# A change to a kernel

A Trainium2 kernel in Tile for eight cores. Each change is traced through the code before it is run; then its result is given, and at the end why.

## The inputs

From the reference program:

~~~python
D_MODEL = 1024
BATCH = 1
SEQ = 1024
DEPTH = 2
N_MIXERS = 2
RMS_EPS = 1e-6
SB_HEADS = 8
SB_HEAD_DIM = D_MODEL // SB_HEADS
SB_WIDTH = SB_HEADS * SB_HEAD_DIM
Q_BLOCK = 128
HG_HEAD_K = 128
HG_HEADS = D_MODEL // HG_HEAD_K
HG_HEAD_V = D_MODEL // HG_HEADS
HG_KEY_WIDTH = HG_HEADS * HG_HEAD_K
HG_VALUE_WIDTH = HG_HEADS * HG_HEAD_V
CHUNK = 64
kernel_name = "hybrid_stickbreaking_hgrn2_trunk"
_drawn_inputs = setup_float32
def setup_float32(seed: int = 0) -> dict:
    key = jax.random.key(0)
    ks = jax.random.split(key, 12)
    n_a = (DEPTH + 1) // 2
    n_b = DEPTH // 2
    def normal(k, shape, scale):
        return jax.random.normal(k, shape, jnp.float32) * scale
    return {
        "x": normal(ks[0], (BATCH, SEQ, D_MODEL), 1.0),
        "sb_norm": 1.0 + normal(ks[1], (n_a, D_MODEL), 0.02),
        "sb_w_in": normal(ks[2], (n_a, D_MODEL, 4 * SB_WIDTH), D_MODEL ** -0.5),
        "sb_q_gain": 1.0 + normal(ks[3], (n_a, SB_HEAD_DIM), 0.02),
        "sb_k_gain": 1.0 + normal(ks[4], (n_a, SB_HEAD_DIM), 0.02),
        "sb_w_out": normal(ks[5], (n_a, SB_WIDTH, D_MODEL), SB_WIDTH ** -0.5),
        "hg_norm": 1.0 + normal(ks[6], (n_b, D_MODEL), 0.02),
        "hg_w_in": normal(ks[7], (n_b, D_MODEL, 2 * HG_KEY_WIDTH + 2 * HG_VALUE_WIDTH), D_MODEL ** -0.5),
        "hg_o_gain": 1.0 + normal(ks[8], (n_b, HG_HEAD_V), 0.02),
        "hg_w_out": normal(ks[9], (n_b, HG_VALUE_WIDTH, D_MODEL), HG_VALUE_WIDTH ** -0.5),
        "hg_lb_logits": normal(ks[10], (DEPTH, HG_KEY_WIDTH), 0.1),
    }
def setup_float32(seed=0):
    import zlib
    import numpy as np
    out = dict(_drawn_inputs(seed))
    spreads = {}
    factors = {'sb_norm': 4.118,
     'sb_q_gain': 8.0,
     'sb_k_gain': 8.0,
     'hg_norm': 3.879,
     'hg_o_gain': 5.51,
     'hg_lb_logits': 8.0}
    for name, (base, spread) in spreads.items():
        noise = np.random.default_rng([zlib.crc32(name.encode()), seed]).standard_normal(out[name].shape)
        drawn = base * np.exp(spread * noise) if base else spread * noise
        out[name] = __import__('jax').numpy.asarray(drawn.astype(out[name].dtype))
    for name, factor in factors.items():
        out[name] = (out[name] * factor).astype(out[name].dtype)
    return out
def setup_inputs():
    return {k: jnp.asarray(v).astype(jnp.bfloat16) for k, v in setup_float32(0).items()}
~~~

## The kernel

This version passes the check below.

~~~python
import contextlib
import numpy as np
import ml_dtypes
import concourse.bass as bass
from concourse import mybir
BF = mybir.dt.bfloat16
F32 = mybir.dt.float32
F16 = mybir.dt.float16
U16 = mybir.dt.uint16
ALU = mybir.AluOpType
AF = mybir.ActivationFunctionType
NPBF = ml_dtypes.bfloat16
EPS = 1e-6
SEQ = 1024
LEVELS = (1, 2, 4, 8, 16, 32, 64)
PIECES = ((0, 2), (2, 2), (4, 2), (6, 1), (7, 1))
def input_shard_spec():
    eight = ("core_a", "core_b", "hbm")
    return {
        "sb_w_out": (None, None, eight),
        "hg_w_out": (None, None, eight),
        "hg_lb_logits": (None, eight),
    }
def level_masks():
    m = np.zeros((128, len(LEVELS), 64), np.float32)
    s = np.arange(128)
    for li, b in enumerate(LEVELS):
        odd = np.concatenate([np.arange(o, o + b) for o in range(b, 128, 2 * b)])
        m[:, li, :] = (s[:, None] // b + 1 == odd[None, :] // b) & ((s[:, None] // b) % 2 == 0)
    return m.reshape(128, -1)
def weave(streams):
    begun, done, live = {}, {}, []
    waiting = dict(streams)
    while waiting or live:
        for name in list(waiting):
            gen, start = waiting[name]
            t = start(done, begun)
            if t is not None:
                begun[name] = t
                live.append([t, name, gen])
                del waiting[name]
        live.sort(key=lambda e: e[0])
        e = live[0]
        try:
            e[0] += next(e[2])
        except StopIteration:
            done[e[1]] = e[0]
            live.remove(e)
def kernel(tc, ins, outs):
    nc = tc.nc
    out = outs[0]
    pe, act, dve, pool, sp = nc.tensor, nc.scalar, nc.vector, nc.gpsimd, nc.sync
    with contextlib.ExitStack() as st:
        cst = st.enter_context(tc.sbuf_pool(name="cst", bufs=1))
        big = st.enter_context(tc.sbuf_pool(name="big", bufs=1))
        wk = st.enter_context(tc.sbuf_pool(name="wk", bufs=2))
        pZ = st.enter_context(tc.psum_pool(name="pZ", bufs=1))
        pT = st.enter_context(tc.psum_pool(name="pT", bufs=1))
        pO = st.enter_context(tc.psum_pool(name="pO", bufs=1))
        pX = st.enter_context(tc.psum_pool(name="pX", bufs=3))
        pY = st.enter_context(tc.psum_pool(name="pY", bufs=2))
        def const(name, arr, eng, dt):
            t = cst.tile(list(arr.shape), dt, name=name)
            eng.dma_start(out=t[:], in_=nc.inline_tensor(arr, name="tab_" + name)[:])
            return t
        pid = sp.partition_id()
        x = ins["x"][0]
        xt = [big.tile([128, 1024], BF, name="xt%d" % b, tag="xt%d" % (b % 6)) for b in range(8)]
        eye = np.eye(128, dtype=np.float32)
        IB = const("IB", eye.astype(NPBF), sp, BF)
        G = cst.tile([32, 128], BF, name="G")
        dve.memset(G[:], 0.0)
        act.dma_start(out=G[0:8, :], in_=ins["sb_norm"][0].rearrange("(k p) -> k p", p=128))
        act.dma_start(out=G[8:16, :], in_=ins["hg_norm"][0].rearrange("(k p) -> k p", p=128))
        act.dma_start(out=G[16:17, :], in_=ins["sb_q_gain"][:, :])
        act.dma_start(out=G[17:18, :], in_=ins["sb_k_gain"][:, :])
        act.dma_start(out=G[18:19, :], in_=ins["hg_o_gain"][:, :])
        act.dma_start(out=G[19:21, :], in_=ins["hg_lb_logits"][:, :])
        sp.dma_start(out=xt[0][:], in_=x[0:128, :])
        W1r = big.tile([128, 8, 4, 128], BF, name="W1r", tag="Wr")
        w1v = ins["sb_w_in"][0].rearrange("(k p) (j c) -> p k j c", p=128, j=4)
        for k in range(8):
            sp.dma_start(out=W1r[:, k], in_=w1v[:, k, :, bass.ds(pid * 128, 128)])
        for b in range(1, 8):
            sp.dma_start(out=xt[b][:], in_=x[b * 128:b * 128 + 128, :])
        neg = np.where(np.arange(128)[None, :] >= np.arange(128)[:, None], -1e30, 0.0)
        NEG = const("NEG", neg.astype(np.float32).astype(NPBF), sp, BF)
        xc = big.tile([128, 8, 128], BF, name="xc")
        sp.dma_start(out=xc[:], in_=x.rearrange("(b p) d -> p b d", p=128)[:, :, bass.ds(pid * 128, 128)])
        Wo1 = big.tile([128, 8, 128], BF, name="Wo1")
        sp.dma_start(out=Wo1[:], in_=ins["sb_w_out"][0].rearrange("(k p) c -> p k c", p=128))
        W2r = big.tile([128, 8, 4, 128], BF, name="W2r", tag="Wr")
        w2v = ins["hg_w_in"][0].rearrange("(k p) (j c) -> p k j c", p=128, j=4)
        for k in range(8):
            sp.dma_start(out=W2r[:, k], in_=w2v[:, k, :, bass.ds(pid * 128, 128)])
        LM = const("LM", level_masks().astype(NPBF), sp, BF)
        Wo2 = big.tile([128, 8, 128], BF, name="Wo2")
        sp.dma_start(out=Wo2[:], in_=ins["hg_w_out"][0].rearrange("(k p) c -> p k c", p=128))
        mh = cst.tile([128, 8], F32, name="mh")
        dve.memset(mh[:], -0.5)
        onesb = cst.tile([128, 1], BF, name="onesb")
        dve.memset(onesb[:], 1.0)
        ones32 = cst.tile([128, 128], F32, name="ones32")
        dve.memset(ones32[:], 1.0)
        oga = [big.tile([128, 8, n * 128], BF, name="oga%d" % p) for p, (_, n) in enumerate(PIECES)]
        u2a = [big.tile([128, 8, n * 130], U16, name="u2a%d" % p) for p, (_, n) in enumerate(PIECES)]
        o2a = [big.tile([128, 8, n * 128], BF, name="o2a%d" % p) for p, (_, n) in enumerate(PIECES)]
        oua = [big.tile([128, 8, n * 128], BF, name="oua%d" % p) for p, (_, n) in enumerate(PIECES)]
        msg = [big.tile([128, n * 130], U16, name="msg%d" % p) for p, (_, n) in enumerate(PIECES)]
        cc = st.enter_context(tc.collective(
            replica_groups=[list(range(8))], sems=4 * len(PIECES),
            shared_outs=[t[:] for t in oga + u2a + o2a + oua]))
        semq = list(cc.sems)
        def gather(dst, src):
            s = semq.pop(0)
            inc = cc.remote_dma_broadcast_einops(dst, src, remote_sem=s, repeat="R p f -> S p R f")
            cc.wait_inc(s, inc, acquire=[dst])
        def rstd(ss, n, cols, tag):
            m = wk.tile([128, cols], F32, name="rm" + tag)
            dve.tensor_scalar(m[:], ss, 1.0 / n, EPS, ALU.mult, ALU.add)
            r = wk.tile([128, cols], F32, name="rr" + tag)
            pool.tensor_tensor(r[:], m[:], mh[:, 0:cols], ALU.pow)
            return r
        I16 = cst.tile([128, 128], F16, name="I16")
        dve.tensor_copy(I16[:], IB[:])
        I32 = cst.tile([128, 128], F32, name="I32")
        act.copy(I32[:], IB[:])
        pgn = pT.tile([128, 32], BF, name="pgn", tag="T")
        pe.transpose(pgn[:], G[:], IB[0:32, 0:32])
        gf = cst.tile([128, 32], F32, name="gf")
        dve.tensor_copy(gf[:], pgn[:])
        ld = cst.tile([128, 2], F32, name="ld")
        dve.tensor_tensor(ld[:, 0:1], gf[:, 20:21], gf[:, 19:20], ALU.subtract)
        dve.tensor_tensor(ld[:, 1:2], gf[:, 19:20], gf[:, 20:21], ALU.subtract)
        lb = cst.tile([128, 2], F32, name="lb")
        act.activation(lb[:], ld[:], AF.Sigmoid)
        W1 = big.tile([128, 8, 512], F16, name="W1")
        W2 = big.tile([128, 8, 512], F16, name="W2")
        def scale_w(dst, src, g0):
            for k in range(8):
                dve.tensor_scalar(dst[:, k, :], src[:, k].rearrange("p j c -> p (j c)"),
                                  gf[:, g0 + k:g0 + k + 1], None, ALU.mult)
        xT = [big.tile([128, 8, 128], BF, name="xT%d" % b) for b in range(8)]
        rx = {}
        qT = big.tile([128, SEQ], F16, name="qT")
        kT = big.tile([128, SEQ], F16, name="kT")
        V = big.tile([128, 8, 128], BF, name="V")
        scale = 128.0 ** -0.5
        def prep(b):
            px = pX.tile([128, 8, 128], BF, name="px", tag="X")
            for k in range(8):
                pe.transpose(px[:, k, :], xt[b][:, k * 128:(k + 1) * 128], IB[:])
            dve.tensor_copy(xT[b][:, 0:4, :], px[:, 0:4, :])
            act.copy(xT[b][:, 4:8, :], px[:, 4:8, :])
            jx = wk.tile([128, 1024], BF, name="jx")
            ssx = wk.tile([128, 1], F32, name="ssx")
            act.activation(jx[:], xt[b][:], AF.Square, accum_out=ssx[:])
            m = wk.tile([128, 1], F32, name="rmx")
            dve.tensor_scalar(m[:], ssx[:], 1.0 / 1024, EPS, ALU.mult, ALU.add)
            rx[b] = big.tile([128, 1], F32, name="rx%d" % b)
            pool.tensor_tensor(rx[b][:], m[:], mh[:, 0:1], ALU.pow)
        silg = {}
        def proj1(b):
            pj = pX.tile([128, 512], F32, name="pj", tag="X")
            for k in range(8):
                pe.matmul(pj[:], lhsT=xT[b][:, k, :], rhs=W1[:, k, :], start=k == 0, stop=k == 7)
            yield 0.9
            r = rx[b]
            ssq = wk.tile([128, 2], F32, name="ssq")
            jk = wk.tile([128, 256], BF, name="jk")
            for i in range(2):
                act.activation(jk[:, i * 128:i * 128 + 128], pj[:, i * 128:i * 128 + 128], AF.Square,
                               scale=r[:], accum_out=ssq[:, i:i + 1])
            qk = wk.tile([128, 256], F16, name="qk")
            dve.tensor_scalar(qk[:], pj[:, 0:256], r[:], None, ALU.mult)
            sg = wk.tile([128, 128], F16, name="sg")
            act.activation(sg[:], pj[:, 384:512], AF.Sigmoid, scale=r[:])
            act.activation(V[:, b, :], pj[:, 256:384], AF.Copy, scale=r[:])
            rq = rstd(ssq[:], 128, 2, "q")
            yield 0.7
            silg[b] = big.tile([128, 128], F16, name="silg%d" % b)
            dve.scalar_tensor_tensor(silg[b][:], pj[:, 384:512], r[:], sg[:], ALU.mult, ALU.mult)
            dg = wk.tile([128, 2, 128], F16, name="dg")
            pt = pY.tile([128, 2, 128], F32, name="pt", tag="Y")
            for i in range(2):
                dve.tensor_scalar(dg[:, i, :], I16[:], rq[:, i:i + 1], None, ALU.mult)
                pe.matmul(pt[:, i, :], lhsT=qk[:, i * 128:i * 128 + 128], rhs=dg[:, i, :], start=True, stop=True)
            sl = slice(b * 128, b * 128 + 128)
            act.activation(qT[:, sl], pt[:, 0, :], AF.Copy, scale=gf[:, 16:17])
            dve.tensor_scalar(kT[:, sl], pt[:, 1, :], gf[:, 17:18], None, ALU.mult)
            yield 0.4
        def attend(b, og):
            L = (b + 1) * 128
            C = wk.tile([128, SEQ], F32, name="C")
            P = wk.tile([128, SEQ + 1], F32, name="P")
            w = wk.tile([128, SEQ], BF, name="w")
            wT = wk.tile([128, SEQ], BF, name="wT")
            dve.memset(P[:, L:L + 1], 1.0)
            parts = [(s, min(512, L - s)) for s in range(0, L, 512)][::-1]
            for s, n in parts:
                z = pZ.tile([128, 512], F32, name="z", tag="Z")
                last = s + n == L
                pe.matmul(z[:, 0:n], lhsT=qT[:, L - 128:L], rhs=kT[:, s:s + n], start=True, stop=not last)
                if last:
                    pe.matmul(z[:, n - 128:n], lhsT=IB[:], rhs=NEG[:], start=False, stop=True)
                act.activation(C[:, s:s + n], z[:, 0:n], AF.Sigmoid, scale=-scale)
                cr = C[:, s:s + n][:, ::-1]
                dve.tensor_tensor_scan(P[:, s:s + n][:, ::-1], cr, cr, 1.0 if last else P[:, s + n:s + n + 1],
                                       ALU.mult, ALU.bypass)
                pool.tensor_tensor(w[:, s:s + n], P[:, s + 1:s + n + 1], P[:, s:s + n], ALU.subtract)
                yield 0.8
            po = pO.tile([128, 128], F32, name="po", tag="O")
            first = True
            for s, n in parts:
                pw = pT.tile([128, 512], BF, name="pw", tag="T")
                for i in range(0, n, 128):
                    pe.transpose(pw[:, i:i + 128], w[:, s + i:s + i + 128], IB[:])
                act.copy(wT[:, s:s + n], pw[:, 0:n])
                for i in range(0, n, 128):
                    blk = (s + i) // 128
                    pe.matmul(po[:], lhsT=wT[:, s + i:s + i + 128], rhs=V[:, blk, :],
                              start=first, stop=(s == 0 and i == n - 128))
                    first = False
                yield 0.8
            ot = wk.tile([128, 128], BF, name="ot")
            dve.tensor_tensor(ot[:], po[:], silg[b][:], ALU.mult)
            pgt = pT.tile([128, 128], BF, name="pgt", tag="T")
            pe.transpose(pgt[:], ot[:], IB[:])
            act.copy(og, pgt[:])
            yield 0.8
        def attention(p):
            b0, nb = PIECES[p]
            og = big.tile([128, nb * 128], BF, name="og%d" % p)
            for b in range(b0, b0 + nb):
                while b not in loaded:
                    yield 0.3
                yield from attend(b, og[:, (b - b0) * 128:(b - b0) * 128 + 128])
            gather(oga[p][:], og[:])
            yield 0.1
        S = [big.tile([128, 128], F32, name="S%d" % i) for i in range(2)]
        S16 = [big.tile([128, 128], F16, name="SH%d" % i) for i in range(2)]
        def layer2(p):
            b0, NB = PIECES[p]
            PT = NB * 128
            ph = pX.tile([128, PT], F32, name="ph", tag="X")
            for r in range(8):
                pe.matmul(ph[:], lhsT=Wo1[:, r, :], rhs=oga[p][:, r, :], start=r == 0, stop=False)
            for i in range(NB):
                pe.matmul(ph[:, i * 128:i * 128 + 128], lhsT=xc[:, b0 + i, :], rhs=IB[:],
                          start=False, stop=i == NB - 1)
            h = msg[p][:, 0:PT].bitcast(F16)
            sqh = wk.tile([128, PT], BF, name="sqh")
            act.activation(sqh[:], ph[:], AF.Square)
            dve.tensor_copy(h, ph[:])
            yield 1.2
            pss = pY.tile([128, NB], F32, name="pss", tag="Y")
            for i in range(NB):
                pe.matmul(pss[:, i:i + 1], lhsT=sqh[:, i * 128:i * 128 + 128], rhs=onesb[:], start=True, stop=True)
            act.copy(msg[p][:, PT:].bitcast(F32), pss[:])
            gather(u2a[p][:], msg[p][:])
            yield 3.0
            ua = u2a[p][:, :, 0:PT].bitcast(F16)
            sr = wk.tile([128, NB], F32, name="sr")
            dve.tensor_reduce(sr[:], u2a[p][:, :, PT:].bitcast(F32).rearrange("p r b -> p b r"),
                              mybir.AxisListType.X, ALU.add)
            rh = rstd(sr[:], 1024, NB, "h")
            pf = pX.tile([128, 2, PT], F32, name="pf", tag="X")
            pq = pX.tile([128, 2, PT], F32, name="pq", tag="X")
            def project(dst, j):
                for k in range(8):
                    pe.matmul(dst, lhsT=W2[:, k, j * 128:j * 128 + 128], rhs=ua[:, k, :],
                              start=k == 0, stop=k == 7)
            project(pf[:, 0, :], 1)
            rd = wk.tile([128, NB, 128], F32, name="rd")
            prb = pY.tile([128, PT], F32, name="prb", tag="Y")
            for i in range(NB):
                dve.tensor_scalar(rd[:, i, :], I32[:], rh[:, i:i + 1], None, ALU.mult)
            pe.matmul(prb[:], lhsT=ones32[:], rhs=rd[:].rearrange("p b t -> p (b t)"), start=True, stop=True)
            rb = wk.tile([128, PT], F32, name="rb")
            act.copy(rb[:], prb[:])
            yield 1.5
            tf = wk.tile([128, PT], F32, name="tf")
            dve.tensor_tensor(tf[:], pf[:, 0, :], rb[:], ALU.mult)
            sf = wk.tile([128, PT], F32, name="sf")
            act.activation(sf[:], tf[:], AF.Sigmoid)
            project(pq[:, 0, :], 0)
            project(pq[:, 1, :], 3)
            yield 1.0
            T = [wk.tile([128, PT >> l], F32, name="T%d" % l) for l in range(8)]
            dve.tensor_scalar(T[0][:], sf[:], lb[:, 1:2], lb[:, 0:1], ALU.mult, ALU.add)
            QK = wk.tile([128, 2, PT], F16, name="QK")
            dve.tensor_scalar(QK[:, 1, :], T[0][:], -1.0, 1.0, ALU.mult, ALU.add)
            for l in range(7):
                tv = T[l][:].rearrange("p (n c) -> p n c", c=2)
                pool.tensor_tensor(T[l + 1][:], tv[:, :, 0], tv[:, :, 1], ALU.mult)
            tq = wk.tile([128, 2, PT], F16, name="tq")
            dve.tensor_tensor(tq[:], pq[:], rb[:].unsqueeze(1).broadcast_to([128, 2, PT]), ALU.mult)
            sq2 = wk.tile([128, 2, PT], F16, name="sq2")
            act.activation(sq2[:], tq[:], AF.Sigmoid)
            qg = wk.tile([128, 2, PT], F16, name="qg")
            dve.tensor_tensor(qg[:], tq[:], sq2[:], ALU.mult)
            q0 = qg[:, 0, :]
            dve.tensor_tensor(QK[:, 0, :], q0, T[0][:], ALU.mult)
            yield 1.5
            for i in range(NB):
                for k in range(8):
                    pe.matmul(pf[:, 1, i * 128:i * 128 + 128], lhsT=ua[:, k, i * 128:i * 128 + 128],
                              rhs=W2[:, k, 256:384], start=k == 0, stop=k == 7)
            iv = wk.tile([128, PT], F16, name="iv")
            for i in range(NB):
                act.activation(iv[:, i * 128:i * 128 + 128], pf[:, 1, i * 128:i * 128 + 128], AF.Copy,
                               scale=rh[:, i:i + 1])
            yield 1.0
            ps = [pX.tile([128, 7, 64], F32, name="ps", tag="X") for _ in range(NB)]
            pd = pY.tile([128, NB, 128], F32, name="pd", tag="Y")
            for c in range(NB):
                sl = slice(c * 128, c * 128 + 128)
                pe.matmul(pd[:, c, :], lhsT=QK[:, 1, sl], rhs=q0[:, sl], start=True, stop=True)
            SD = wk.tile([128, NB, 128], BF, name="SD")
            for l, b in enumerate(LEVELS):
                for c in range(NB):
                    sl = slice(c * 128, c * 128 + 128)
                    qv = QK[:, 0, sl].rearrange("p (n c b) -> p n c b", c=2, b=b)
                    pe.matmul(ps[c][:, l, :], lhsT=QK[:, 1, sl], rhs=qv[:, :, 1, :], start=True, stop=True)
                n = PT // (2 * b)
                tv = T[l][:].rearrange("p (n c) -> p n c", c=2)
                for e in range(2):
                    v = QK[:, e, :].rearrange("p (n c b) -> p n c b", c=2, b=b)[:, :, 1 - e, :]
                    dve.tensor_tensor(v, v, tv[:, :, e].unsqueeze(2).broadcast_to([128, n, b]), ALU.mult)
                if l == 0:
                    dve.tensor_tensor(SD[:], pd[:], IB[:].unsqueeze(1).broadcast_to([128, NB, 128]), ALU.mult)
                yield 0.75
            po = pY.tile([128, PT], F32, name="po2", tag="Y")
            for c in range(NB):
                g = b0 + c
                while len(stated) < g:
                    yield 0.2
                sl = slice(c * 128, c * 128 + 128)
                SM = wk.tile([128, 7, 64], BF, name="SM")
                dve.tensor_tensor(SM[:], ps[c][:], LM[:].rearrange("p (l t) -> p l t", l=7), ALU.mult)
                pe.matmul(po[:, sl], lhsT=iv[:, sl], rhs=SD[:, c, :], start=True, stop=False)
                for l, b in enumerate(LEVELS):
                    ov = po[:, sl].rearrange("p (n c b) -> p n c b", c=2, b=b)[:, :, 1, :]
                    pe.matmul(ov, lhsT=iv[:, sl], rhs=SM[:, l, :], start=False, stop=(l == 6 and g == 0))
                if g:
                    pe.matmul(po[:, sl], lhsT=S16[g % 2][:], rhs=QK[:, 0, sl], start=False, stop=True)
                yield 0.9
                if g < 7:
                    pk = pX.tile([128, 128], F16, name="pk", tag="X")
                    pe.transpose(pk[:], QK[:, 1, sl], I16[:])
                    KT = wk.tile([128, 128], F16, name="KT")
                    act.copy(KT[:], pk[:])
                    pU = pX.tile([128, 128], F32, name="pU", tag="X")
                    pe.matmul(pU[:], lhsT=KT[:], rhs=iv[:, sl], start=True, stop=True)
                    Sn = S[(g + 1) % 2]
                    if g:
                        dve.scalar_tensor_tensor(Sn[:], S[g % 2][:], T[7][:, c:c + 1], pU[:], ALU.mult, ALU.add)
                    else:
                        dve.tensor_copy(Sn[:], pU[:])
                    act.copy(S16[(g + 1) % 2][:], Sn[:])
                    stated.append(g)
                    yield 0.9
            sq = wk.tile([128, PT], BF, name="sq")
            act.activation(sq[:], po[:], AF.Square)
            og2 = wk.tile([128, PT], F32, name="og2")
            dve.tensor_tensor(og2[:], po[:], qg[:, 1, :], ALU.mult)
            pn = pY.tile([128, NB], F32, name="pn", tag="Y")
            for i in range(NB):
                pe.matmul(pn[:, i:i + 1], lhsT=sq[:, i * 128:i * 128 + 128], rhs=onesb[:], start=True, stop=True)
            ro = rstd(pn[:], 128, NB, "o")
            yield 2.0
            dr = wk.tile([128, NB, 128], F32, name="dr")
            for i in range(NB):
                dve.tensor_scalar(dr[:, i, :], I32[:], ro[:, i:i + 1], None, ALU.mult)
            pr = pY.tile([128, PT], F32, name="pr", tag="Y")
            pe.matmul(pr[:], lhsT=ones32[:], rhs=dr[:].rearrange("p b t -> p (b t)"), start=True, stop=True)
            o2g = big.tile([128, PT], BF, name="o2g%d" % p)
            dve.scalar_tensor_tensor(o2g[:], og2[:], gf[:, 18:19], pr[:], ALU.mult, ALU.mult)
            gather(o2a[p][:], o2g[:])
            yield 2.5
            pz = pX.tile([128, NB, 128], F32, name="pz", tag="X")
            for i in range(NB):
                sl = slice(i * 128, i * 128 + 128)
                for rr in range(8):
                    pe.matmul(pz[:, i, :], lhsT=o2a[p][:, rr, sl], rhs=Wo2[:, rr, :], start=rr == 0, stop=False)
                pe.matmul(pz[:, i, :], lhsT=h[:, sl], rhs=I16[:], start=False, stop=True)
            ob = big.tile([128, PT], BF, name="ob%d" % p)
            act.copy(ob[:], pz[:].rearrange("p b t -> p (b t)"))
            gather(oua[p][:], ob[:])
            for i in range(NB):
                g = b0 + i
                sp.dma_start(out=out[0, g * 128:g * 128 + 128, :].rearrange("p (r c) -> p r c", c=128),
                             in_=oua[p][:, :, i * 128:i * 128 + 128])
            yield 1.0
        def load():
            for b in range(8):
                prep(b)
                if b == 0:
                    scale_w(W1, W1r, 0)
                yield from proj1(b)
                loaded.append(b)
                if b == 4:
                    scale_w(W2, W2r, 8)
        loaded, stated = [], []
        n = len(PIECES)
        streams = {"load": (load(), lambda done, begun: 0.0)}
        for p in range(n):
            def begin_a(done, begun, p=p):
                if p == 0:
                    return 4.2
                return done.get("a%d" % (p - 1))
            def begin_l(done, begun, p=p):
                if "a%d" % p not in done or (p and "l%d" % (p - 1) not in begun):
                    return None
                return max(done["a%d" % p] + 2.0, begun["l%d" % (p - 1)] + 8.0 if p else 0.0)
            streams["a%d" % p] = (attention(p), begin_a)
            streams["l%d" % p] = (layer2(p), begin_l)
        weave(streams)
~~~

## The check

Each version is built for the chip and then run in the instruction-level simulator with its race detector on. The run must end, and the outputs must be finite and agree with the reference within bounds. A version can fail by a data race, a semaphore race, a deadlock, NaN or inf, wrong values, a read of memory that it has not written, or a refusal by the build. The simulator fills memory that was never written with NaN and refuses most reads of bytes that still belong to an earlier tile. Tile gives a tile its slot at its first write; tiles of one tag take their slots in the order in which the code first writes them, while other ready work may be reordered; a deadlock over slots is found when the kernel is built. The race detector takes semaphore waits and drains, with what follows from them, as order. Queue order serves between TensorE's matmuls and transposes, except in the row-tile case below; on another engine it does not order a compute instruction's write after an earlier compute instruction's read, whatever the distance. It also counts as data races, when nothing orders them, two engines on one PSUM bank and 32-partition quadrant, reads included; two matmuls from different row tiles of one tiling mode into one bank and quadrant; and two Pool instructions in which different Q7 cores both read or both write the same 16 partitions, the cores being counted from each operand's start partition. A wait on an engine's compute instruction covers its earlier compute instructions. Most reads of SBUF or PSUM bytes last written under another tensor's name are refused, padding included.

## Change 1, to the kernel above

~~~diff
--- before.py
+++ after.py
@@ -65,6 +65,8 @@
             return t
         pid = sp.partition_id()
         x = ins["x"][0]
+        xown = big.tile([128, 1024], BF, name="xown")
+        sp.dma_start(out=xown[:], in_=x[bass.ds(pid * 128, 128), :])
         xt = [big.tile([128, 1024], BF, name="xt%d" % b, tag="xt%d" % (b % 6)) for b in range(8)]
         eye = np.eye(128, dtype=np.float32)
         IB = const("IB", eye.astype(NPBF), sp, BF)
@@ -102,14 +104,15 @@
         dve.memset(onesb[:], 1.0)
         ones32 = cst.tile([128, 128], F32, name="ones32")
         dve.memset(ones32[:], 1.0)
+        rxa = big.tile([128, 8, 1], F32, name="rxa")
         oga = [big.tile([128, 8, n * 128], BF, name="oga%d" % p) for p, (_, n) in enumerate(PIECES)]
         u2a = [big.tile([128, 8, n * 130], U16, name="u2a%d" % p) for p, (_, n) in enumerate(PIECES)]
         o2a = [big.tile([128, 8, n * 128], BF, name="o2a%d" % p) for p, (_, n) in enumerate(PIECES)]
         oua = [big.tile([128, 8, n * 128], BF, name="oua%d" % p) for p, (_, n) in enumerate(PIECES)]
         msg = [big.tile([128, n * 130], U16, name="msg%d" % p) for p, (_, n) in enumerate(PIECES)]
         cc = st.enter_context(tc.collective(
-            replica_groups=[list(range(8))], sems=4 * len(PIECES),
-            shared_outs=[t[:] for t in oga + u2a + o2a + oua]))
+            replica_groups=[list(range(8))], sems=4 * len(PIECES) + 1,
+            shared_outs=[t[:] for t in [rxa] + oga + u2a + o2a + oua]))
         semq = list(cc.sems)
         def gather(dst, src):
             s = semq.pop(0)
@@ -121,6 +124,11 @@
             r = wk.tile([128, cols], F32, name="rr" + tag)
             pool.tensor_tensor(r[:], m[:], mh[:, 0:cols], ALU.pow)
             return r
+        jx = big.tile([128, 1024], BF, name="jx")
+        ssx = wk.tile([128, 1], F32, name="ssx")
+        act.activation(jx[:], xown[:], AF.Square, accum_out=ssx[:])
+        rown = rstd(ssx[:], 1024, 1, "x")
+        gather(rxa[:], rown[:])
         I16 = cst.tile([128, 128], F16, name="I16")
         dve.tensor_copy(I16[:], IB[:])
         I32 = cst.tile([128, 128], F32, name="I32")
@@ -141,7 +149,6 @@
                 dve.tensor_scalar(dst[:, k, :], src[:, k].rearrange("p j c -> p (j c)"),
                                   gf[:, g0 + k:g0 + k + 1], None, ALU.mult)
         xT = [big.tile([128, 8, 128], BF, name="xT%d" % b) for b in range(8)]
-        rx = {}
         qT = big.tile([128, SEQ], F16, name="qT")
         kT = big.tile([128, SEQ], F16, name="kT")
         V = big.tile([128, 8, 128], BF, name="V")
@@ -152,34 +159,28 @@
                 pe.transpose(px[:, k, :], xt[b][:, k * 128:(k + 1) * 128], IB[:])
             dve.tensor_copy(xT[b][:, 0:4, :], px[:, 0:4, :])
             act.copy(xT[b][:, 4:8, :], px[:, 4:8, :])
-            jx = wk.tile([128, 1024], BF, name="jx")
-            ssx = wk.tile([128, 1], F32, name="ssx")
-            act.activation(jx[:], xt[b][:], AF.Square, accum_out=ssx[:])
-            m = wk.tile([128, 1], F32, name="rmx")
-            dve.tensor_scalar(m[:], ssx[:], 1.0 / 1024, EPS, ALU.mult, ALU.add)
-            rx[b] = big.tile([128, 1], F32, name="rx%d" % b)
-            pool.tensor_tensor(rx[b][:], m[:], mh[:, 0:1], ALU.pow)
         silg = {}
         def proj1(b):
             pj = pX.tile([128, 512], F32, name="pj", tag="X")
             for k in range(8):
                 pe.matmul(pj[:], lhsT=xT[b][:, k, :], rhs=W1[:, k, :], start=k == 0, stop=k == 7)
             yield 0.9
-            r = rx[b]
+            r = rxa[:, b, :]
+            qk = wk.tile([128, 256], F16, name="qk")
+            dve.tensor_scalar(qk[:], pj[:, 0:256], r, None, ALU.mult)
             ssq = wk.tile([128, 2], F32, name="ssq")
             jk = wk.tile([128, 256], BF, name="jk")
             for i in range(2):
-                act.activation(jk[:, i * 128:i * 128 + 128], pj[:, i * 128:i * 128 + 128], AF.Square,
-                               scale=r[:], accum_out=ssq[:, i:i + 1])
-            qk = wk.tile([128, 256], F16, name="qk")
-            dve.tensor_scalar(qk[:], pj[:, 0:256], r[:], None, ALU.mult)
+                h = qk[:, i * 128:i * 128 + 128]
+                dve.scalar_tensor_tensor(jk[:, i * 128:i * 128 + 128], h, 1.0, h, ALU.mult, ALU.mult,
+                                         accum_out=ssq[:, i:i + 1])
             sg = wk.tile([128, 128], F16, name="sg")
-            act.activation(sg[:], pj[:, 384:512], AF.Sigmoid, scale=r[:])
-            act.activation(V[:, b, :], pj[:, 256:384], AF.Copy, scale=r[:])
+            act.activation(sg[:], pj[:, 384:512], AF.Sigmoid, scale=r)
+            act.activation(V[:, b, :], pj[:, 256:384], AF.Copy, scale=r)
             rq = rstd(ssq[:], 128, 2, "q")
             yield 0.7
             silg[b] = big.tile([128, 128], F16, name="silg%d" % b)
-            dve.scalar_tensor_tensor(silg[b][:], pj[:, 384:512], r[:], sg[:], ALU.mult, ALU.mult)
+            dve.scalar_tensor_tensor(silg[b][:], pj[:, 384:512], r, sg[:], ALU.mult, ALU.mult)
             dg = wk.tile([128, 2, 128], F16, name="dg")
             pt = pY.tile([128, 2, 128], F32, name="pt", tag="Y")
             for i in range(2):
@@ -251,7 +252,7 @@
             h = msg[p][:, 0:PT].bitcast(F16)
             sqh = wk.tile([128, PT], BF, name="sqh")
             act.activation(sqh[:], ph[:], AF.Square)
-            dve.tensor_copy(h, ph[:])
+            act.copy(h, ph[:])
             yield 1.2
             pss = pY.tile([128, NB], F32, name="pss", tag="Y")
             for i in range(NB):
@@ -283,13 +284,15 @@
             dve.tensor_tensor(tf[:], pf[:, 0, :], rb[:], ALU.mult)
             sf = wk.tile([128, PT], F32, name="sf")
             act.activation(sf[:], tf[:], AF.Sigmoid)
+            sn = wk.tile([128, PT], F32, name="sn")
+            act.activation(sn[:], tf[:], AF.Sigmoid, scale=-1.0)
             project(pq[:, 0, :], 0)
             project(pq[:, 1, :], 3)
             yield 1.0
             T = [wk.tile([128, PT >> l], F32, name="T%d" % l) for l in range(8)]
             dve.tensor_scalar(T[0][:], sf[:], lb[:, 1:2], lb[:, 0:1], ALU.mult, ALU.add)
             QK = wk.tile([128, 2, PT], F16, name="QK")
-            dve.tensor_scalar(QK[:, 1, :], T[0][:], -1.0, 1.0, ALU.mult, ALU.add)
+            act.activation(QK[:, 1, :], sn[:], AF.Copy, scale=lb[:, 1:2])
             for l in range(7):
                 tv = T[l][:].rearrange("p (n c) -> p n c", c=2)
                 pool.tensor_tensor(T[l + 1][:], tv[:, :, 0], tv[:, :, 1], ALU.mult)
@@ -412,7 +415,7 @@
             def begin_l(done, begun, p=p):
                 if "a%d" % p not in done or (p and "l%d" % (p - 1) not in begun):
                     return None
-                return max(done["a%d" % p] + 2.0, begun["l%d" % (p - 1)] + 8.0 if p else 0.0)
+                return max(done["a%d" % p], begun["l%d" % (p - 1)] + 8.0 if p else 0.0)
             streams["a%d" % p] = (attention(p), begin_a)
             streams["l%d" % p] = (layer2(p), begin_l)
         weave(streams)
~~~

### Trace

1. The hunks, in order.
   - `xown` [128,1024] BF in `big`, loaded by `sp` from the core's own 128 rows.
   - `rxa` [128,8,1] F32 becomes the first shared output. `sems` goes from 20 to 21.
   - `jx` moves from `wk` to `big`; `ssx` and `rstd(..., "x")` run once, followed by a `gather` into `rxa`.
   - The `rx` tiles and the per-block Square and power in `prep` go.
   - `proj1` scales by `rxa[:, b, :]`; `ssq` comes from `dve.scalar_tensor_tensor` on `qk`.
   - `h` is copied by `act`. `sn` [128,PT] F32 in `wk` feeds `QK[:, 1, :]`.
   - `begin_l` loses its `+ 2.0`.

2. Does `rxa[:, b, :]` hold the factor for block b? Core r loads rows 128r to 128r+127, so `rown` on partition p belongs to row 128r+p. The pattern "R p f -> S p R f" puts rank r at index r, four bytes at offset 4r. Block 0 reads offset 0, block 4 offset 16, block 7 offset 28. All 32 bytes come from eight ranks, and `cc.wait_inc(s, inc, acquire=[dst])` stands between arrival and the first read. The indexing is right.

3. Are there enough semaphores? There are five pieces with four gathers each (`oga`, `u2a`, `o2a`, `oua`), plus one: 21 pops against `4 * 5 + 1`. The new gather is popped first on every core, so the cores agree on its index. This closes.

4. Is everything `rstd` touches defined and written? The new block stands below `rstd` and `gather`, and `mh` was filled by `dve.memset(mh[:], -0.5)`. `accum_out=ssx[:]` writes `ssx` before the `tensor_scalar`. The Pool operation reads SBUF only. `jx` has one writer and no later user.

5. Can the early gather lock the kernel? Its source depends on `xown`, one Square, one DVE operation and one Pool operation, none of them using a projection. Should the send stand behind the loads on `sp`, `xt[6]` needs the transposes of block 0 and `xt[7]` those of block 1. `px0`, `pj0` and `px1` fit three X slots without `rxa`. `W2r` needs `scale_w(W1, ...)`, which also does not use `rxa`. No cycle appears.

6. Is the changed `ssq` the same number? Before, it was the sum of (r·pj)². Now `qk` holds r·pj in F16, and (h·1)·h is summed into F32. Both inputs are one SBUF tile, so they start in the same quadrant. `jk` is only a discard. The printed lines do not define the builder's accumulator operation; a sum is the evident meaning. F16 rounding is small here.

7. Is `QK[:, 1, :]` still 1 − T[0]? `lb` holds sigmoid(d) and sigmoid(−d), summing to one. T[0] = lb0 + lb1·s, hence 1 − T[0] = lb1·(1 − s) = lb1·sigmoid(−tf). `sn` is that sigmoid and `scale=lb[:, 1:2]` supplies the factor. The values agree.

8. Does `act.copy(h, ph[:])` collide? ScalarE now makes both reads of `ph`, so there is one fewer engine on that bank. The F16 output is in SBUF and remains under `msg`. No hazard.

9. Does the earlier `begin_l` put a read before its write in code? Load advances 2.0 per block, so `scale_w(W2, ...)` is issued at 10.0. `a0` starts at 4.2 and spends 2.4 + 2.4 + 0.1, ending at 9.1. `l0` first uses `W2` after 1.2 + 3.0, at 13.3. At that time `pf` and `pq` take two X slots, leaving one through which `px7` and `pj7` pass in turn. Layers still start at least 8.0 apart. This closes.

10. Is there room in SBUF? The Trainium skill's SBUF page gives 224 KiB minus a 16 KiB descriptor scratch, about 208 KiB, or 212992 bytes. Tiles are padded to 32 bytes per partition. `big` after the change:
    - six `xt` slots 12288, `Wr` 8192, `xc`, `Wo1`, `Wo2` 6144: 26624;
    - `oga`, `o2a`, `oua` 49152 and `u2a` 16640: 92416;
    - `msg` 3·544 + 2·288 = 2208, `W1`, `W2` 16384, `xT` 16384: 127392;
    - `qT`, `kT`, `V` 6144, `silg` 2048, `og` 2048, `S` 1024, `S16` 512, `o2g` 2048, `ob` 2048: 143264;
    - `xown` 2048, `jx` 2048, `rxa` 32: 147392.

11. `cst`: `IB`, `G`, `NEG` 768, `LM` 896, `mh` and `onesb` 64, `ones32` 512, `I16` 256, `I32` 512, `gf` 128, `ld` and `lb` 64: 3200.

12. `wk`, per buffer:
    - eight `rm`/`rr` tags 256, `ssx`, `ssq`, `sr` 96;
    - `jk` 512, `qk` 512, `sg` 256, `dg` 512;
    - `C` 4096, `P` 4128, `w` and `wT` 4096, `ot` 256;
    - `sqh` 512, `rd` and `rb` 2048, `tf`, `sf`, `sn` 3072;
    - `T0` to `T7` 2080, `QK`, `tq`, `sq2`, `qg` 4096;
    - `iv`, `SD`, `sq` 1536, `SM` 896, `KT` 256, `og2` and `dr` 2048.
    
    The sum is 31264, and two buffers make 62528.

13. The total is 147392 + 3200 + 62528 = 213120, which is 128 over 212992. The old kernel, by the same count: `big` 143264 + 256 for the eight `rx` tiles = 143520; `wk` 31264 − 1024 (`sn`) − 32 (`rrx`) + 2048 (`jx`) = 32256, doubled 64512. With 3200 that is 211232, under the limit by 1760, consistent with its passing. If single-use tags `ssx`, `rmx` and `rrx` took one slot each, the new total would be 213024, still 32 over.

14. Weighing: values, ordering, semaphores and slots all close. The remaining concern is space: `xown` plus a doubled `sn` outgrow what `jx` gives back. The overrun is tiny and the limit is quoted as approximate, so certainty is limited. The forecast is a build refusal for lack of SBUF; should it fit, the riskiest access is the cross-core read of `rxa`, closed by its `wait_inc`.

Verdict before the run: the build refuses it (chance of passing: 42 in 100).

### Result

The version was refused by the build.

~~~text
ValueError: Not enough space for pool "wk" with 61.0625 kb per partition, max_allocated=0 in MemoryType.SB. There was 60.78125 kb per partition left
Pool allocated at kernel.py:69
~~~

## Trying a fix

Steps 10 to 13 found it. The requested 61.0625 kb is 62528 bytes, exactly step 12's count for "wk". The 60.78125 kb left is 62240, so the pool lacks 288, not 128: the space left is 160 smaller than step 13 assumes. Dropping the 2048-byte discard `jx` covers that.

~~~diff
--- before.py
+++ after.py
@@ -125,7 +125,6 @@
             pool.tensor_tensor(r[:], m[:], mh[:, 0:cols], ALU.pow)
             return r
-        jx = big.tile([128, 1024], BF, name="jx")
         ssx = wk.tile([128, 1], F32, name="ssx")
-        act.activation(jx[:], xown[:], AF.Square, accum_out=ssx[:])
+        act.activation(xown[:], xown[:], AF.Square, accum_out=ssx[:])
         rown = rstd(ssx[:], 1024, 1, "x")
         gather(rxa[:], rown[:])
~~~

`xown` has no later reader, so its squares may replace it. `big` falls by 2048 to 145344, leaving 64288 bytes for the 62528 of "wk", a margin of 1760. The new risk is the exact in-place Square, one elementwise instruction with the same shape and dtype on both sides. What the refusal hid carries more doubt: the accumulator form of `scalar_tensor_tensor`, the four-byte broadcast rows, and slot order in X. Chance of passing: 77 in 100.

The patched version passed the check.

The pass confirms that the pools fit once `jx` is gone and that the in-place Square is accepted; the patched version was not run on a chip. The patch cures the fault and keeps all of change 1, giving up only the intact `xown`, which nothing reads later. Letting `jx` share a slot with the later `qT`, also 2048 bytes, would be another place, which no run tested.

## Why change 1 failed

The padded bytes per partition of every tag, times its `bufs`, summed over all SBUF pools open at the same time, must fit what the build leaves for tiles; the refusal names the pool that no longer fits, not necessarily the one that grew. Here `wk` shrinks by 1984 bytes, from 64512 to 62528, while `big` grows by 3872, so change 1 adds 1888 in all: `xown` 2048, `sn` 2048 over two buffers, `rrx` 64 and `rxa` 32, less 2048 for the second `jx` buffer and 256 for the eight `rx` tiles.

What protected these lines before was the old kernel's margin, 1600 bytes against the budget that the message implies. The Trainium skill's SBUF page gives about 208 KiB usable; the build left 160 bytes less than that for the printed tiles, a difference that the printed code does not explain.

On a chip. The build refuses this version, so no program exists and nothing reaches a chip.

The trace in hindsight. Step 13 decided it by adding the pools in bytes, and the count of two buffers for every tag in `wk` is confirmed, which settles that step's hedge about single-use tags. Its "128 over 212992" is false against the message: the overrun is 288. Likewise "under the limit by 1760" for the old kernel becomes 1600. Both errors come from taking 208 KiB as exact; the tile sums of steps 10 to 12 recount correctly.

Steps 2 to 9 were not what the refusal turned on; the patched version passes with the lines that they discuss, apart from the `jx` of step 4, which supports their conclusions. One sentence of step 9 is false: at 13.3 only `pf` takes an X slot, because a slot is given at the first write and `pq` is first written 1.5 later, at 14.8. `px7` and `pj7` are first written from 14.0 on, before `pq`, and `pq` follows into a slot that is released; the slots still close.

To carry over. When a change adds tiles to a kernel close to the SBUF limit, add every SBUF pool open at the same time in padded bytes, each tag times its `bufs`, and treat the "≈208 KiB" of the SBUF page as approximate: here the build left 160 bytes less than that figure gives.
